# A change to a kernel

A Trainium2 kernel in Tile. Each change is traced through the code before it is run; then its result is given, and at the end why.

## The inputs

From the reference program:

~~~python
D_MODEL = 1024
BATCH = 1
SEQ = 1024
DEPTH = 2
N_MEM = 256
A_HEADS = 4
A_QK_DIM = 64
A_V_DIM = 2 * A_QK_DIM
A_QK_COLS = A_HEADS * 2 * A_QK_DIM
A_WIDTH = A_HEADS * A_V_DIM
POOL_WINDOWS = (2, 4, 8, 16)
POOL_GROUPS = len(POOL_WINDOWS)
POOL_GROUP_DIM = (D_MODEL // 2) // POOL_GROUPS
POOL_WIDTH = POOL_GROUPS * POOL_GROUP_DIM
EVEN_IN = 2 * A_QK_COLS + A_WIDTH + POOL_WIDTH
EVEN_MIX = A_WIDTH + POOL_WIDTH
CONV_WIDTH = 3
CONV_DIM = D_MODEL
X_HEADS = 4
X_HEAD_DIM = D_MODEL // X_HEADS
D_FF = 4 * D_MODEL
REL_BUCKETS = 32
REL_MAX_EXACT = REL_BUCKETS // 2
REL_MAX_DIST = 128
Q_BLOCK = 128
N_EVEN = (DEPTH + 1) // 2
N_ODD = DEPTH // 2
EPS = 1e-6
kernel_name = "hybrid_diffattn_pool_shortconv_trunk"
_drawn_inputs = setup_inputs
def setup_inputs(seed: int = 0) -> dict:
    key = jax.random.key(seed)
    ks = iter(jax.random.split(key, 32))
    f32 = jnp.float32
    def nrm(shape, scale):
        return jax.random.normal(next(ks), shape, f32) * scale
    def gain(shape):
        return 1.0 + nrm(shape, 0.02)
    return {
        "x": nrm((BATCH, SEQ, D_MODEL), 1.0),
        "mem": nrm((BATCH, N_MEM, D_MODEL), 1.0),
        "rel_bias": nrm((REL_BUCKETS, A_HEADS), 0.5),
        "mem_norm_g": gain((D_MODEL,)),
        "norm_mix_g": gain((DEPTH, D_MODEL)),
        "norm_xattn_g": gain((DEPTH, D_MODEL)),
        "norm_mlp_g": gain((DEPTH, D_MODEL)),
        "final_norm_g": gain((D_MODEL,)),
        "ab_w_in": nrm((N_EVEN, D_MODEL, EVEN_IN), D_MODEL ** -0.5),
        "ab_w_out": nrm((N_EVEN, EVEN_MIX, D_MODEL), EVEN_MIX ** -0.5),
        "lambda_q1": nrm((N_EVEN, A_QK_DIM), 0.1),
        "lambda_k1": nrm((N_EVEN, A_QK_DIM), 0.1),
        "lambda_q2": nrm((N_EVEN, A_QK_DIM), 0.1),
        "lambda_k2": nrm((N_EVEN, A_QK_DIM), 0.1),
        "subln_g": gain((N_EVEN, A_V_DIM)),
        "pool_w": nrm((N_EVEN, POOL_GROUPS, POOL_GROUP_DIM, POOL_GROUP_DIM), POOL_GROUP_DIM ** -0.5),
        "pool_scale": 1.0 + nrm((N_EVEN, POOL_WIDTH), 0.1),
        "conv_w_in": nrm((N_ODD, D_MODEL, 3 * CONV_DIM), D_MODEL ** -0.5),
        "conv_w": nrm((N_ODD, CONV_WIDTH, CONV_DIM), CONV_WIDTH ** -0.5),
        "conv_w_out": nrm((N_ODD, CONV_DIM, D_MODEL), CONV_DIM ** -0.5),
        "xattn_wq": nrm((DEPTH, D_MODEL, D_MODEL), D_MODEL ** -0.5),
        "xattn_wkv": nrm((DEPTH, D_MODEL, 2 * D_MODEL), D_MODEL ** -0.5),
        "xattn_wo": nrm((DEPTH, D_MODEL, D_MODEL), D_MODEL ** -0.5),
        "mlp_w1": nrm((DEPTH, D_MODEL, D_FF), D_MODEL ** -0.5),
        "mlp_w2": nrm((DEPTH, D_FF, D_MODEL), D_FF ** -0.5),
    }
def setup_inputs(seed=0):
    import zlib
    import numpy as np
    out = dict(_drawn_inputs(seed))
    spreads = {}
    factors = {'mem_norm_g': 8.0,
     'norm_xattn_g': 8.0,
     'final_norm_g': 8.275,
     'lambda_q1': 8.0,
     'subln_g': 4.846,
     'norm_mlp_g': 2.817}
    for name, (base, spread) in spreads.items():
        noise = np.random.default_rng([zlib.crc32(name.encode()), seed]).standard_normal(out[name].shape)
        drawn = base * np.exp(spread * noise) if base else spread * noise
        out[name] = __import__('jax').numpy.asarray(drawn.astype(out[name].dtype))
    for name, factor in factors.items():
        out[name] = (out[name] * factor).astype(out[name].dtype)
    return out
~~~

## The kernel

This version passes the check below.

~~~python
import math
from contextlib import ExitStack
import numpy as np
import concourse.bass as bass
import concourse.tile as tile
from concourse import mybir
from concourse._compat import with_exitstack
from concourse.masks import make_identity
F32 = mybir.dt.float32
F32R = mybir.dt.float32r
AF = mybir.ActivationFunctionType
ALU = mybir.AluOpType
AX = mybir.AxisListType
P = 128
D = 1024
S = 1024
KT = D // P
M = 256
H = 512
EPS = 1e-6
NEG = -1.0e30
LAMBDA_INIT = 0.8 - 0.6 * math.exp(0.0)
NSLOT = 44
WR = 4
RATE = 1.9
YGAP = 6
GROUPS = (3, 2, 1, 0)
IN_ORDER = {mybir.EngineType.PE, mybir.EngineType.Activation, mybir.EngineType.DVE}
G_MIX, G_X, G_MLP, G_FIN, G_MEM = (0, 8), (16, 24), (32, 40), 48, 56
C_CONV, C_PSC, C_SUB = 64, 88, 92
NVEC = 93
@with_exitstack
def hybrid_trunk(ctx: ExitStack, tc: tile.TileContext, xT, memT, vecs, lams, rel, onehot, negrow, invcnt,
                 w_qk0, w_in, w_out, pool_w, conv_in, conv_out, wq, wkv, wo, w1, w2, out):
    nc = tc.nc
    cp = ctx.enter_context(tc.tile_pool(name="cp", bufs=1))
    sb = ctx.enter_context(tc.tile_pool(name="sb", bufs=1))
    small = ctx.enter_context(tc.tile_pool(name="small", bufs=8))
    pp = ctx.enter_context(tc.tile_pool(name="pp", bufs=2, space=bass.MemoryType.PSUM))
    dp = ctx.enter_context(tc.tile_pool(name="dp", bufs=1, space=bass.MemoryType.DRAM))
    def slot(name, dt=F32, shape=(P, S)):
        return sb.tile(list(shape), dt, tag="A", bufs=NSLOT, name=name)
    def pair(name, shape=(P, S)):
        return slot(f"{name}h", F32R, shape), slot(f"{name}l", F32R, shape)
    def psg(name, shape=(P, S)):
        return pp.tile(list(shape), F32, tag="g", bufs=2, name=name)
    def psb(name, shape=(P, H), tag="b"):
        return pp.tile(list(shape), F32, tag=tag, bufs=2, name=name)
    def f32(t):
        return t.bitcast(F32)
    def half(h):
        return slice(h * H, (h + 1) * H)
    def cut(hi, lo, src, scale=None):
        if scale is None:
            nc.scalar.activation(hi, src, AF.Copy)
            nc.vector.tensor_sub(lo, src, f32(hi))
        else:
            nc.scalar.activation(hi, src, AF.Copy, scale=scale)
            nc.vector.scalar_tensor_tensor(lo, src, scale, f32(hi), op0=ALU.mult, op1=ALU.subtract)
    FLAT = (P, KT, P)
    order = [(FLAT, w_in[8])]
    for h in range(1, 4):
        order.append((FLAT, w_in[12 + GROUPS[h - 1]]))
        order += [(FLAT, w_in[4 * i + h]) for i in range(3)]
    order.append((FLAT, w_in[12 + GROUPS[3]]))
    for l in range(2):
        order += [((P, 2, H), wkv[l, c, kp]) for c in range(4) for kp in range(4)]
    order += [(FLAT, w_out[n]) for n in range(KT)]
    for l in range(2):
        if l == 1:
            for j in range(KT):
                order += [(FLAT, conv_in[i * KT + j]) for i in (1, 2, 0)]
            order += [(FLAT, conv_out[n]) for n in range(KT)]
        order += [(FLAT, wq[l, 2 * p], wq[l, 2 * p + 1]) for p in range(KT // 2)]
        order += [(FLAT, wo[l, n]) for n in range(KT)]
        order += [(FLAT, w1[l, 2 * p], w1[l, 2 * p + 1]) for p in range(4 * KT // 2)]
        order += [(FLAT, w2[l, c, 2 * p], w2[l, c, 2 * p + 1]) for c in range(4) for p in range(KT // 2)]
    tails = {len(order) - 1}
    raws, cuts = {}, []
    state = dict(loaded=0, held=0, group=0, unit=0, used=0)
    def w_load():
        while state["loaded"] < len(order):
            shape, *srcs = order[state["loaded"]]
            if state["held"] + len(srcs) > WR:
                return
            u = state["loaded"]
            raws[u] = []
            for i, src in enumerate(srcs):
                raw = sb.tile(list(shape), F32, tag="wr", bufs=WR, name=f"wr{u}_{i}")
                nc.sync.dma_start(raw, src)
                raws[u].append(raw)
            state["held"] += len(srcs)
            state["loaded"] += 1
    def w_cut():
        u, g = state["unit"], state["group"]
        if u >= len(order):
            return
        shape = list(order[u][0])
        raw = raws[u]
        hi = sb.tile(shape, F32R, tag="wh", bufs=2, name=f"wh{u}_{g}")
        lo = sb.tile(shape, F32R, tag="wl", bufs=2, name=f"wl{u}_{g}")
        done = False
        if len(raw) == 1:
            cut(hi, lo, raw[0])
            done = True
        else:
            a, b = raw[0], raw[1]
            if g == 0 and u in tails:
                t = sb.tile(shape, F32, tag="wt", bufs=1, name=f"wt{u}")
                raw.append(t)
                nc.vector.tensor_add(t[:, 4:], b[:, :4], b[:, 4:])
                nc.vector.tensor_sub(t[:, :4], b[:, :4], a[:, :4])
                nc.vector.tensor_sub(b[:, :4], a[:, :4], t[:, 4:])
                cut(hi, lo, a)
                nc.vector.tensor_add(a[:, 4:], a[:, 4:], b[:, :4])
            elif u in tails:
                if g < 3:
                    cut(hi, lo, raw[g])
                else:
                    cut(hi[:, :4], lo[:, :4], a[:, 4:])
                    done = True
            elif g == 0:
                t = sb.tile(shape, F32, tag="wt", bufs=1, name=f"wt{u}")
                raw.append(t)
                nc.vector.tensor_add(t[:, 4:], b[:, :4], b[:, 4:])
                nc.vector.tensor_sub(t[:, :4], a[:, :4], t[:, 4:])
                cut(hi, lo, a)
                nc.vector.tensor_sub(a[:, :4], b[:, :4], a[:, :4])
                nc.vector.tensor_add(a[:, 4:], a[:, 4:], t[:, :4])
            elif g == 1:
                cut(hi, lo, raw[2])
            elif g == 2:
                cut(hi, lo, a)
            else:
                cut(hi[:, :4], lo[:, :4], b[:, 4:])
                done = True
        cuts.append((hi, lo))
        state["group"] += 1
        if done:
            state["held"] -= min(len(raw), 2)
            state["unit"] += 1
            state["group"] = 0
            w_load()
    def w_next():
        while len(cuts) < state["used"] + 2 and state["unit"] < len(order):
            w_cut()
        state["used"] += 1
        return cuts[state["used"] - 1]
    class Act:
        def __init__(self):
            self.t = {}
        def part(self, k, i, h):
            return self.t[k][i][:, half(h)]
    class Halves(Act):
        def put(self, name, k, src):
            t = [slot(f"{name}{k}_{h}", F32R) for h in range(2)]
            self.t[k] = t
            for h in range(2):
                cut(t[h][:, :H], t[h][:, H:], src[:, half(h)])
        def part(self, k, i, h):
            return self.t[k][h][:, i * H : (i + 1) * H]
    def steps(outs, w, act, k, ks=KT):
        hi, lo = w
        for wt, i in ((hi, 0), (hi, 1), (lo, 0)):
            for h, ps in outs:
                nc.tensor.matmul(ps, wt[:, k, :], act.part(k, i, h),
                                 start=(k == 0 and wt is hi and i == 0), stop=(k == ks - 1 and wt is lo))
    def gemm(act, name, hooks=None):
        w = w_next()
        ps = psg(name)
        for k in range(KT):
            if hooks and k in hooks:
                hooks[k]()
            steps([(h, ps[:, half(h)]) for h in range(2)], w, act, k)
        return ps
    def gemm_halves(act, name, evac):
        w = w_next()
        for h in range(2):
            ps = psb(f"{name}_{h}", tag="f")
            for k in range(KT):
                steps([(h, ps)], w, act, k)
                yield
            evac(ps, h)
    SPLIT = ((0, 0, 0, True), (0, 1, 1, True), (1, 0, 0, False), (1, 1, 2, True), (2, 0, 0, False), (2, 1, 2, False),
             (3, 0, 0, False))
    ADDS = ([(0, 0)], [(0, 0)], [(0, 1)], [(1, 1)], [(1, 1)], [(0, 1)], [(1, 0)])
    TAIL = ((0, 0, 0, True), (0, 1, 1, True), (1, 0, 0, False), (3, 0, 1, True), (2, 0, 0, False), (1, 1, 2, True),
            (2, 1, 0, True))
    TAIL_ADDS = ([(0, 0)], [(0, 0)], [(0, 1)], [(1, 0)], [(1, 0), (1, 1)], [(1, 1), (0, 1)], [(0, 1)])
    class Split:
        def __init__(self, name):
            self.name, self.g = name, {}
        def group(self, g, j, raw):
            nm = f"{self.name}_{g}_{j}"
            if g < 3:
                self.g[g, j] = pair(nm)
                cut(*self.g[g, j], raw)
            else:
                t = slot(nm, F32R)
                self.g[g, j] = t[:, :H], t[:, H:]
                cut(*self.g[g, j], raw)
        def part(self, g, s, j, i):
            return self.g[g, j][i][:, s * H : (s + 1) * H]
    def combine(r0, r1, t, t4):
        nc.vector.tensor_sub(t[:, H:], r1[:, :H], r0[:, :H])
        nc.vector.tensor_sub(t[:, :H], t[:, H:], r1[:, H:])
        nc.vector.tensor_sub(r1[:, :H], r1[:, :H], r1[:, H:])
        nc.vector.tensor_add(t4, r0[:, H:], t[:, :H])
    def split_gemm(act, name, evac, hooks=None, first=False, tail=False):
        x, yz = psb(f"{name}_x", tag="f"), psg(f"{name}_yz")
        banks = x, yz[:, :H], yz[:, H:]
        ws, seen = [], set()
        nk = KT // 2
        def steps_of(i, ks):
            g, s, b, new = (TAIL if tail else SPLIT)[i]
            w = ws[i // 2]
            for j in ks:
                for n, (a, c) in enumerate(((0, 0), (0, 1), (1, 0))):
                    nc.tensor.matmul(banks[b], w[a][:, 4 * (i % 2) + j, :], act.part(g, s, j, c),
                                     start=(new and j == 0 and n == 0), stop=(j == nk - 1 and n == 2),
                                     skip_group_check=True)
        def out(i):
            with tc.high_priority():
                for n, h in (TAIL_ADDS if tail else ADDS)[i]:
                    evac(n, h, banks[(TAIL if tail else SPLIT)[i][2]], (n, h) not in seen)
                    seen.add((n, h))
        for i in range(7):
            if i % 2 == 0:
                ws.append(w_next())
            for fn in (hooks or {}).get(i, ()):
                fn()
            if first and i < 4:
                if i % 2 == 1:
                    early, late = ((0, 1), (0, 1)) if i == 1 else ((3, 2), (2, 3))
                    for q in early:
                        steps_of(q, range(nk - 1))
                    for q in late:
                        steps_of(q, range(nk - 1, nk))
                        out(q)
            else:
                steps_of(i, range(nk))
                out(i)
    def merged(*hooks):
        return {i: [f for h in hooks for f in h.get(i, ())] for i in range(7)}
    class Norm:
        def __init__(self, name, d=D):
            self.name, self.d, self.acc, self.rps = name, d, {}, {}
            self.ms = small.tile([P, KT], F32, tag="ms", name=f"{name}_ms")
            self.rcol = small.tile([P, KT], F32, tag="rcol", name=f"{name}_rcol")
            self.rbc = None
        def add(self, src, h=None):
            cs = slice(0, S) if h is None else half(h)
            if None not in self.acc:
                self.acc[None] = slot(f"{self.name}_acc")
                nc.scalar.activation(self.acc[None], src, AF.Square)
            else:
                acc, sq = self.acc[None], slot(f"{self.name}_sq")
                nc.scalar.activation(sq[:, cs], src, AF.Square)
                nc.vector.tensor_add(acc[:, cs], acc[:, cs], sq[:, cs])
        def stage1(self, halves=(0, 1)):
            for h in halves:
                acc = self.acc[None]
                ps = psb(f"{self.name}_n{h}", (P, 4, P))
                for i in range(4):
                    c = (4 * h + i) * P
                    nc.tensor.transpose(ps[:, i, :], acc[:, c : c + P], ident)
                nc.vector.tensor_reduce(self.ms[:, 4 * h : 4 * h + 4], ps, axis=AX.X, op=ALU.add)
            cs = slice(4 * halves[0], 4 * halves[-1] + 4)
            nc.vector.tensor_scalar(self.ms[:, cs], self.ms[:, cs], 1.0 / self.d, EPS, op0=ALU.mult, op1=ALU.add)
            nc.gpsimd.tensor_tensor(self.rcol[:, cs], self.ms[:, cs], mhalf[:, cs], op=ALU.pow)
        def stage2(self, halves=(0, 1)):
            if self.rbc is None:
                self.rbc = slot(f"{self.name}_rbc")
            for h in halves:
                ps = psb(f"{self.name}_b{h}", (P, 4, P))
                for i in range(4):
                    j = 4 * h + i
                    nc.tensor.transpose(ps[:, i, :], self.rcol[:, j : j + 1].to_broadcast([P, P]), ident)
                self.rps[h] = ps.rearrange("p a b -> p (a b)")
                nc.scalar.activation(self.rbc[:, half(h)], self.rps[h], AF.Copy)
    ident = cp.tile([P, P], F32, name="ident")
    make_identity(nc, ident)
    mhalf = cp.tile([P, KT], F32, name="mhalf")
    nc.gpsimd.memset(mhalf, -0.5)
    vec = cp.tile([P, NVEC], F32, name="vec")
    warm = cp.tile([P, KT], F32, name="warm")
    nc.scalar.activation(warm, mhalf, AF.Exp)
    def col(c):
        return vec[:, c : c + 1]
    toep = cp.tile([P, 4, 256], F32, name="toep")
    def bias_tile(h):
        bps = psb(f"bps{h}")
        brow = slot(f"brow{h}")
        nc.tensor.matmul(bps[:, :384], relt[:, h : h + 1].to_broadcast([P, P]), oneh[:, :384],
                         start=True, stop=True)
        nc.vector.tensor_add(brow[:, :384], bps[:, :384], oneh[:, 512:896])
        scr = dp.tile([P, 383], F32, name=f"scr{h}")
        nc.sync.dma_start(scr, brow[:, :383])
        sv = scr[:]
        nc.sync.dma_start(toep[:, h, :],
                          bass.AP(tensor=sv.tensor, offset=sv.offset + 127, ap=[[382, P], [1, 256]]))
    X = Act()
    n0 = Norm("n0")
    qk_ps = [psg("q0ps"), psg("k0ps")]
    xs = [slot(f"x{k}") for k in range(KT)]
    w0 = [slot(f"w0_{i}", F32, (P, 4, 256)) for i in range(2)]
    w0p = [pair(f"w0p{i}", (P, 4, 256)) for i in range(2)]
    relt = cp.tile([P, 4], F32, name="relt")
    oneh = slot("oneh")
    lt = cp.tile([P, 4, 64], F32, name="lt")
    icnt = cp.tile([P, 4, 16], F32, name="icnt")
    for k in range(KT):
        nc.sync.dma_start(w0[k // 4][:, k % 4, :], w_qk0[k])
        if k == 0:
            nc.sync.dma_start(vec, vecs)
            for h in range(2):
                nc.sync.dma_start(xs[k][:, half(h)], xT[k][:, half(h)])
        else:
            nc.sync.dma_start(xs[k], xT[k])
        if k == 4:
            nc.sync.dma_start(relt, rel)
            nc.sync.dma_start(oneh[:, :384], onehot)
            nc.sync.dma_start(oneh[:, 512:896], negrow.to_broadcast([P, 384]))
            nc.sync.dma_start(lt, lams.to_broadcast([P, 4, 64]))
    w_load()
    nc.sync.dma_start(icnt, invcnt.to_broadcast([P, 4, 16]))
    ps_raw = slot("ps_raw", F32, (P, 4, P))
    nc.sync.dma_start(ps_raw, pool_w)
    first = tc.manual_schedule(engines=IN_ORDER)
    first.__enter__()
    for k in range(KT):
        X.t[k] = pair(f"X{k}")
        wk = [w0p[k // 4][i][:, k % 4, :] for i in range(2)]
        cut(*wk, w0[k // 4][:, k % 4, :])
        for cs in ([half(0), half(1)] if k == 0 else [slice(0, S)]):
            cut(X.t[k][0][:, cs], X.t[k][1][:, cs], xs[k][:, cs], col(G_MIX[0] + k))
        n0.add(xs[k])
        for j in range(2):
            for a, i in ((0, 0), (0, 1), (1, 0)):
                for h in range(2):
                    nc.tensor.matmul(qk_ps[j][:, half(h)], wk[a][:, j * P : (j + 1) * P], X.part(k, i, h),
                                     start=(k == 0 and a == 0 and i == 0), stop=(k == KT - 1 and a > 0))
        if k >= KT - 2:
            w_cut()
    lp = cp.tile([P, 2, 64], F32, name="lp")
    nc.vector.tensor_mul(lp, lt[:, 0:4:2, :], lt[:, 1:4:2, :])
    ls = cp.tile([P, 2], F32, name="ls")
    nc.vector.tensor_reduce(ls, lp, axis=AX.X, op=ALU.add)
    nc.scalar.activation(ls, ls, AF.Exp)
    nlam = cp.tile([P, 1], F32, name="nlam")
    nc.vector.tensor_sub(nlam, ls[:, 1:2], ls[:, 0:1])
    nc.vector.tensor_scalar_add(nlam, nlam, -LAMBDA_INIT)
    sub_g = cp.tile([P, 1], F32, name="sub_g")
    nc.vector.tensor_scalar_mul(sub_g, col(C_SUB), 1.0 - LAMBDA_INIT)
    def scaled_half(ps, h, scale):
        t = slot("e")[:, :H]
        if scale:
            nc.vector.scalar_tensor_tensor(t, ps, scale, n0.rbc[:, half(h)], op0=ALU.mult, op1=ALU.mult)
        else:
            nc.vector.tensor_mul(t, ps, n0.rbc[:, half(h)])
        return t
    def cut_half(t2, h, t):
        cut(t2[0][:, half(h)], t2[1][:, half(h)], t)
    def q_evac(t2, scale):
        return lambda ps, h: cut_half(t2, h, scaled_half(ps, h, scale))
    def v_evac(t2):
        def run(ps, h):
            t = scaled_half(ps, h, None)
            ps2 = psb("vt", (P, 4, P))
            for i in range(4):
                nc.tensor.transpose(ps2[:, i, :], t[:, i * P : (i + 1) * P], ident)
            cut(t2[0][:, 4 * h : 4 * h + 4, :], t2[1][:, 4 * h : 4 * h + 4, :], ps2)
        return run
    def heads(h):
        return pair(f"q{h}"), pair(f"k{h}"), pair(f"v{h}", (P, KT, P))
    def evacs(qkv):
        return q_evac(qkv[0], 0.125), q_evac(qkv[1], None), v_evac(qkv[2])
    qkv = {0: heads(0)}
    def fill_v0():
        n0.stage1()
        ready, scaled = [], []
        v0 = gemm_halves(X, "v0", lambda ps, h: ready.append((ps, h)))
        for i, _ in enumerate(v0):
            if 1 <= i < 5:
                bias_tile(i - 1)
            if i == 7:
                n0.stage2()
        for h in range(2):
            for j in range(2):
                scaled.append((qkv[0][j], h, scaled_half(qk_ps[j][:, half(h)], h, 0.125 if j == 0 else None)))
                if len(scaled) == 2:
                    cut_half(*scaled.pop(0))
        cut_half(*scaled.pop(0))
        for e in ready:
            v_evac(qkv[0][2])(*e)
    def fill_qkv(h):
        qkv[h] = heads(h)
        for i, ev in enumerate(evacs(qkv[h])):
            yield from gemm_halves(X, f"qkv{h}_{i}", ev)
    fill_v0()
    first.__exit__(None, None, None)
    pw = pair("pw", (P, 4, P))
    cut(*pw, ps_raw)
    y_t, wait = {}, []
    def soon(n, fn):
        wait.append([n, fn])
    def tock():
        for e in list(wait):
            e[0] -= 1
            if e[0] <= 0:
                wait.remove(e)
                e[1]()
    def fill_u(g):
        w = 2 << g
        nm = f"u{g}"
        u = slot(f"{nm}_u")
        def ev(ps, h):
            nc.vector.tensor_mul(u[:, half(h)], ps, n0.rbc[:, half(h)])
        yield from gemm_halves(X, nm, ev)
        cur = {0: u}
        pc = {}
        def level(lvl):
            sh = 1 << lvl
            nxt = slot(f"{nm}_s{lvl}")
            nc.vector.tensor_add(nxt[:, sh:], cur[lvl][:, sh:], cur[lvl][:, : S - sh])
            nc.scalar.activation(nxt[:, :sh], cur[lvl][:, :sh], AF.Copy)
            cur[lvl + 1] = nxt
        def window():
            c, pl = cur[g + 1], slot(f"{nm}_p")
            nc.vector.tensor_mul(c[:, : w - 1], c[:, : w - 1], icnt[:, g, : w - 1])
            nc.vector.scalar_tensor_tensor(pl, c, 1.0 / w, u, op0=ALU.mult, op1=ALU.subtract)
            pc[0], pc[1] = pair(f"{nm}_p")
            cut(pc[0], pc[1], pl)
            soon(8, tail)
        def tail():
            y = slot(f"y{g}")
            y_t[g] = y
            for h in range(2):
                ps2 = psb(f"{nm}_ps2_{h}")
                for n, (a, b) in enumerate(((0, 0), (0, 1), (1, 0))):
                    nc.tensor.matmul(ps2, pw[a][:, g, :], pc[b][:, half(h)], start=(n == 0), stop=(n == 2))
                nc.scalar.activation(y[:, half(h)], ps2, AF.Copy, scale=col(C_PSC + g))
        for lvl in range(g + 1):
            soon(4 + 6 * lvl, lambda lvl=lvl: level(lvl))
        soon(4 + 6 * (g + 1), window)
    o_t = {}
    def attention():
        units = [(h, qi) for h in range(4) for qi in range(KT)]
        st = {}
        def qk(u):
            h, qi = units[u]
            q, k, _ = qkv[h]
            L = (qi + 1) * P
            nm = f"s{h}_{qi}"
            st[u] = dict(negm=small.tile([P, 2], F32, tag="negm", name=f"{nm}_negm"),
                         den=small.tile([P, 2], F32, tag="den", name=f"{nm}_den"),
                         pr=[slot(f"{nm}_p{i}") for i in range(2)])
            ps = [psg(f"{nm}_{m}") for m in range(2)]
            for m in range(2):
                st[u]["ps", m] = ps[m]
            c0 = 0
            while c0 < L:
                c1 = c0 + min(max(L - c0, 256), 512)
                for n, (a, b) in enumerate(((0, 0), (0, 1), (1, 0))):
                    for m in range(2):
                        rows = slice(64 * m, 64 * m + 64)
                        nc.tensor.matmul(ps[m][:, c0:c1], q[a][rows, qi * P : (qi + 1) * P], k[b][rows, c0:c1],
                                         start=(n == 0), stop=(n == 2))
                c0 = c1
        def soft(u, m):
            h, qi = units[u]
            L = (qi + 1) * P
            s = st[u]
            ps = s["ps", m]
            lo_c = max(L - 256, 0)
            nc.vector.tensor_add(ps[:, lo_c:L], ps[:, lo_c:L], toep[:, h, 256 - (L - lo_c) :])
            nc.vector.tensor_reduce(s["negm"][:, m : m + 1], ps[:, :L], axis=AX.X, op=ALU.max, negate=True)
            nc.scalar.activation(s["pr"][m][:, :L], ps[:, :L], AF.Exp, bias=s["negm"][:, m : m + 1],
                                 accum_out=s["den"][:, m : m + 1])
        def mix(u):
            h, qi = units[u]
            L = (qi + 1) * P
            s = st[u]
            pr = s["pr"]
            rden = small.tile([P, 2], F32, tag="rden", name=f"rden{u}")
            nc.vector.reciprocal(rden, s["den"])
            nc.vector.tensor_mul(rden[:, 1:2], rden[:, 1:2], nlam)
            nc.scalar.activation(pr[0][:, :L], pr[0][:, :L], AF.Copy, scale=rden[:, 0:1])
            nc.vector.scalar_tensor_tensor(pr[0][:, :L], pr[1][:, :L], rden[:, 1:2], pr[0][:, :L],
                                           op0=ALU.mult, op1=ALU.add)
        at = {}
        def turn(u):
            h, qi = units[u]
            p, j = qi // 2, qi % 2
            cs = slice(j * P, (j + 1) * P)
            if j == 0:
                at[h, p] = [pair(f"at{h}_{p}_{g}", (P, 4, 256)) for g in range(p // 2 + 1)]
            a = at[h, p]
            for g in range(len(a)):
                n = min(4, qi + 1 - 4 * g)
                if n <= 0:
                    continue
                tp = psb(f"tp{u}_{g}", (P, 4, P))
                for i in range(n):
                    ki = 4 * g + i
                    nc.tensor.transpose(tp[:, i, :], st[u]["pr"][0][:, ki * P : (ki + 1) * P], ident)
                cut(a[g][0][:, :n, cs], a[g][1][:, :n, cs], tp[:, :n, :])
            if j == 0:
                kz = qi + 1
                for i in range(2):
                    nc.gpsimd.memset(f32(a[kz // 4][i][:, kz % 4, cs]), 0.0)
            del st[u]
        def pv(h, p):
            if p == 0:
                o_t[h] = slot(f"o{h}")
            a, v = at.pop((h, p)), qkv[h][2]
            po = psb(f"po{h}_{p}")
            last = 2 * p + 1
            for ki in range(last + 1):
                for n, (i, j) in enumerate(((0, 0), (0, 1), (1, 0))):
                    nc.tensor.matmul(po[:, :256], v[i][:, ki, :], a[ki // 4][j][:, ki % 4, :],
                                     start=(ki == 0 and n == 0), stop=(ki == last and n == 2))
            nc.scalar.activation(o_t[h][:, p * 256 : (p + 1) * 256], po[:, :256], AF.Copy)
        pend = []
        def later(n, fn):
            pend.append([n, fn])
        def tick():
            for e in list(pend):
                e[0] -= 1
                if e[0] <= 0:
                    pend.remove(e)
                    e[1]()
        def sub_ln(h):
            sn = Norm(f"sub{h}", P)
            sn.add(o_t[h])
            def fin():
                sn.stage2()
                nc.vector.scalar_tensor_tensor(o_t[h], o_t[h], sub_g, sn.rbc, op0=ALU.mult, op1=ALU.mult)
            def mid():
                sn.stage1()
                later(2, fin)
            later(1, mid)
        def pv_last(h):
            pv(h, 3)
            sub_ln(h)
        def cost(u):
            return 1.0 + 5.0 * (units[u][1] + 1) / KT
        qk(0)
        yield 0, cost(0) / 3
        soft(0, 0)
        soft(0, 1)
        yield 0, cost(0) / 3
        for u in range(len(units)):
            h, qi = units[u]
            nx = u + 1 < len(units)
            yield u, cost(u) / 3
            if nx:
                qk(u + 1)
            mix(u)
            tick()
            yield u, cost(u) / 3
            if nx:
                soft(u + 1, 0)
            turn(u)
            if nx:
                soft(u + 1, 1)
            if qi % 2 == 1:
                later(1, (lambda h=h: pv_last(h)) if qi == 7 else (lambda h=h, p=qi // 2: pv(h, p)))
            yield u, cost(u) / 3
        while pend:
            yield len(units), 2.0
            tick()
    mem = {}
    def mem_load():
        mem["raw"] = [slot(f"mem{i}", F32, (P, 4, M)) for i in range(2)]
        for i in range(2):
            nc.sync.dma_start(mem["raw"][i], memT[i])
    def mem_parts():
        mh = mem["raw"]
        acc = slot("macc", F32, (P, 2, M))
        x = [pair(f"mem{i}", (P, 4, M)) for i in range(2)]
        mem["x"] = [x[0][0], x[1][0]], [x[0][1], x[1][1]]
        def squares(i):
            msq = slot(f"msq{i}", F32, (P, 4, M))
            nc.scalar.activation(msq, mh[i], AF.Square)
            nc.vector.tensor_reduce(acc[:, i, :], msq.rearrange("p k m -> p m k"), axis=AX.X, op=ALU.add)
        def parts(k):
            i, kk = k // 4, k % 4
            cut(x[i][0][:, kk, :], x[i][1][:, kk, :], mh[i][:, kk, :], col(G_MEM + k))
        def rms():
            nc.vector.tensor_add(acc[:, 0, :], acc[:, 0, :], acc[:, 1, :])
            ps = psb("mnps", (P, 4, P))
            for i in range(2):
                nc.tensor.transpose(ps[:, i, :], acc[:, 0, i * P : (i + 1) * P], ident)
            ms = small.tile([P, KT], F32, tag="ms", name="mms")
            nc.vector.tensor_reduce(ms[:, :2], ps[:, :2, :], axis=AX.X, op=ALU.add)
            nc.vector.tensor_scalar(ms[:, :2], ms[:, :2], 1.0 / D, EPS, op0=ALU.mult, op1=ALU.add)
            mem["r"] = cp.tile([P, 2], F32, name="rm")
            nc.gpsimd.tensor_tensor(mem["r"], ms[:, :2], mhalf[:, :2], op=ALU.pow)
        for k in range(KT):
            soon(4 + k, lambda k=k: parts(k))
        for i in range(2):
            soon(13 + 2 * i, lambda i=i: squares(i))
        soon(18, rms)
    kvd = {}
    def fill_kv(l):
        pend = []
        for c in range(4):
            nm = f"kv{l}_{c}"
            ps = [psb(f"{nm}_ps{mt}", tag="f") for mt in range(2)]
            for kp in range(4):
                w = w_next()
                for kk in range(2):
                    k = 2 * kp + kk
                    for mt in range(2):
                        for n, (i, j) in enumerate(((0, 0), (0, 1), (1, 0))):
                            nc.tensor.matmul(ps[mt], mem["x"][i][k // 4][:, k % 4, mt * P : (mt + 1) * P],
                                             w[j][:, kk, :],
                                             start=(k == 0 and n == 0), stop=(k == KT - 1 and n == 2))
                        yield
                if kp == 0:
                    for fn in pend:
                        fn()
                    pend = []
            d = dp.tile([P, S], F32, name=f"{nm}_d")
            kvd[l, c] = d
            t = slot(f"{nm}_t", F32, (P, 2, H))
            for mt in range(2):
                nc.scalar.activation(t[:, mt, :], ps[mt], AF.Copy, scale=mem["r"][:, mt : mt + 1])
            if c < 2:
                def fin(nm=nm, t=t, d=d):
                    t2 = slot(f"{nm}_t2", F32, (P, 4, M))
                    for jj in range(2):
                        tp = psb(f"{nm}_tp{jj}", (P, 2, M))
                        for j in range(2):
                            for mt in range(2):
                                nc.tensor.transpose(tp[:, j, mt * P : (mt + 1) * P],
                                                    t[:, mt, (2 * jj + j) * P : (2 * jj + j + 1) * P], ident)
                        nc.scalar.activation(t2[:, 2 * jj : 2 * jj + 2, :], tp, AF.Copy)
                    nc.scalar.dma_start(d, t2.rearrange("p a b -> p (a b)"))
                pend.append(fin)
            else:
                nc.scalar.dma_start(d, t.rearrange("p a b -> p (a b)"))
    def chain():
        for h in range(1, 4):
            yield from fill_u(GROUPS[h - 1])
            if h == 3:
                mem_load()
            yield from fill_qkv(h)
        mem_parts()
        yield from fill_u(GROUPS[3])
        yield from fill_kv(0)
    fill = chain()
    done = 0
    def run_fill(n):
        nonlocal done
        for _ in range(n):
            if next(fill, "end") == "end":
                return False
            tock()
            done += 1
        return True
    per_head = 4 * 2 * KT
    credit = 0.0
    for u, w in attention():
        if u % KT == KT - 1 and u // KT < 3:
            run_fill(max(0, (u // KT + 1) * per_head - done))
        credit += w * RATE
        n = int(credit)
        credit -= n
        run_fill(n)
    while run_fill(1):
        pass
    while wait:
        tock()
    Y = Halves()
    for i, _ in enumerate(fill_kv(1)):
        if i % YGAP == 0 and i // YGAP < KT:
            k = (0, 1, 2, 4, 5, 6, 7, 3)[i // YGAP]
            Y.put("Y", k, o_t[k] if k < 4 else y_t[k - 4])
    hd = {n: xT[n] for n in range(KT)}
    def h_load(n, name):
        t = slot(f"{name}h{n}")
        nc.sync.dma_start(t, hd[n])
        return t
    def h_store(n, t, name):
        hd[n] = dp.tile([P, S], F32, name=f"{name}hd{n}")
        nc.scalar.dma_start(hd[n], t)
    def operand(nx, n, t, g_col, name):
        nx.t[n] = pair(f"{name}_x{n}")
        cut(*nx.t[n], t, col(g_col + n))
    def residual(act, g_col, name, split=False):
        nx, nn = (Split(f"{name}_x") if split else Act()), Norm(name)
        ahead = [h_load(0, name), h_load(1, name)]
        r = [None, None]
        for n in range(KT):
            t = ahead.pop(0)
            if n + 2 < KT:
                ahead.append(h_load(n + 2, name))
            if split and n % 2 == 0:
                r = [slot(f"{name}_r{n}_{h}") for h in range(2)]
            j = n // 2
            def scaled(h):
                nc.scalar.activation(r[h][:, half(n % 2)], t[:, half(h)], AF.Copy, scale=col(g_col + n))
            if split and n == KT - 1:
                w, ps = w_next(), psg(f"{name}_{n}")
                for h in range(2):
                    for k in range(KT):
                        steps([(h, ps[:, half(h)])], w, act, k)
                    nc.vector.tensor_add(t[:, half(h)], t[:, half(h)], ps[:, half(h)])
                    scaled(h)
                    if h == 0:
                        nx.group(0, j, r[0])
                        nn.add(t[:, half(h)], h)
                    else:
                        w_cut()
            else:
                ps = gemm(act, f"{name}_{n}")
                nc.vector.tensor_add(t, t, ps)
                if split:
                    for h in range(2):
                        scaled(h)
                    if n % 2 == 1:
                        nx.group(0, j, r[0])
                else:
                    operand(nx, n, t, g_col, name)
                nn.add(t)
            if split and n % 2 == 1:
                tt, t4 = (slot(f"{name}_t{i}_{j}") for i in range(2))
                combine(r[0], r[1], tt, t4[:, :H])
                nx.group(1, j, tt)
                if n < KT - 1:
                    nx.group(2, j, r[1])
                    nx.group(3, j, t4[:, :H])
            if split and n == KT - 1:
                nx.late = {2: [lambda: nx.group(2, j, r[1])], 3: [lambda: nn.add(t[:, half(1)], 1)],
                           4: [lambda: nx.group(3, j, t4[:, :H]), lambda: h_store(n, t, name)]}
            else:
                h_store(n, t, name)
        return nx, nn
    X, nrm = residual(Y, G_X[0], "X1", split=True)
    def cross(l, X, nrm, g_next, name):
        kvp = {}
        def kv_get(c):
            for cc, sh in ((c, (P, 4, M)), (2 + c, (P, 2, H))):
                t = slot(f"{name}kv{cc}", F32, sh)
                nc.sync.dma_start(t.rearrange("p a b -> p (a b)"), kvd[l, cc])
                kvp[cc] = pair(f"{name}kv{cc}", sh)
                nc.scalar.activation(kvp[cc][0], t, AF.Copy)
                nc.vector.tensor_sub(kvp[cc][1], t, f32(kvp[cc][0]))
        rc = small.tile([P, KT], F32, tag="rc16", name=f"{name}_rc16")
        Q = Act()
        def query(p, hooks):
            r = [slot(f"{name}q{p}_r{n}") for n in range(2)]
            for n in range(2):
                Q.t[2 * p + n] = pair(f"{name}q{2 * p + n}")
            def evac(n, h, ps, new):
                q, d = [x[:, half(h)] for x in Q.t[2 * p + n]], r[n][:, half(h)]
                if (n, h) == (1, 0):
                    cut(*q, ps)
                elif new:
                    nc.scalar.activation(d, ps, AF.Copy)
                else:
                    nc.vector.tensor_add(d, d, ps)
                    if (n, h) == (1, 1):
                        cut(*q, d)
                    elif h == 1:
                        cut(*Q.t[2 * p], r[0])
            split_gemm(X, f"{name}q{p}", evac, hooks, first=(p == 0))
        def divide():
            nc.vector.tensor_scalar_mul(rc, nrm.rcol, 1.0 / 16.0)
        units = [(h, th) for h in range(4) for th in range(2)]
        st, O = {}, {}
        class OA:
            def part(self, k, i, h):
                return O[k // 2, h][i][:, k % 2, :]
        def score(u):
            h, th = units[u]
            nm = f"{name}s{u}"
            Kp = kvp[h // 2]
            ps = psg(nm, (P, 4, M))
            for i in range(4):
                ti = 4 * th + i
                for d in range(2):
                    for n, (a, b) in enumerate(((0, 0), (0, 1), (1, 0))):
                        nc.tensor.matmul(ps[:, i, :], Q.t[2 * h + d][a][:, ti * P : (ti + 1) * P],
                                         Kp[b][:, 2 * (h % 2) + d, :],
                                         start=(d == 0 and n == 0), stop=(d == 1 and n == 2))
            mx = small.tile([P, 4], F32, tag="mx", name=f"{nm}_mx")
            nc.vector.tensor_reduce(mx, ps, axis=AX.X, op=ALU.max, negate=True)
            nc.vector.tensor_mul(mx, mx, rc[:, 4 * th : 4 * th + 4])
            den = small.tile([P, 4], F32, tag="den4", name=f"{nm}_den")
            pr = slot(f"{nm}_p", F32, (P, 4, M))
            for i in range(4):
                nc.scalar.activation(pr[:, i, :], ps[:, i, :], AF.Exp, bias=mx[:, i : i + 1],
                                     scale=rc[:, 4 * th + i : 4 * th + i + 1], accum_out=den[:, i : i + 1])
            st[u] = pr, den
        def norm_p(u):
            pr, den = st[u]
            rd = small.tile([P, 4], F32, tag="rd4", name=f"{name}rd{u}")
            nc.vector.reciprocal(rd, den)
            for i in range(4):
                nc.vector.tensor_scalar_mul(pr[:, i, :], pr[:, i, :], rd[:, i : i + 1])
        def turn(u):
            pr, _ = st[u]
            pt = pair(f"{name}pt{u}", (P, 2, H))
            for mb in range(2):
                tp = psb(f"{name}tp{u}_{mb}")
                for i in range(4):
                    nc.tensor.transpose(tp[:, i * P : (i + 1) * P], pr[:, i, mb * P : (mb + 1) * P], ident)
                cut(pt[0][:, mb, :], pt[1][:, mb, :], tp)
            st[u] = pt
        def pv(u):
            h, th = units[u]
            pt, Vp = st.pop(u), kvp[2 + h // 2]
            O[h, th] = pair(f"{name}o{u}", (P, 2, H))
            for d in range(2):
                po = psb(f"{name}po{u}_{d}", tag="f")
                c0 = (h % 2) * 256 + d * P
                for mb in range(2):
                    for n, (i, j) in enumerate(((0, 0), (0, 1), (1, 0))):
                        nc.tensor.matmul(po, Vp[i][:, mb, c0 : c0 + P], pt[j][:, mb, :],
                                         start=(mb == 0 and n == 0), stop=(mb == 1 and n == 2))
                cut(O[h, th][0][:, d, :], O[h, th][1][:, d, :], po)
        n = len(units)
        for p, hooks in enumerate((merged(X.late, {5: [nrm.stage1]}), {1: [divide]}, {},
                                   {2: [lambda: kv_get(0)], 4: [lambda: kv_get(1)], 6: [lambda: score(0)]})):
            query(p, hooks)
        norm_p(0)
        for u in range(n + 1):
            if u + 1 < n:
                score(u + 1)
            if u >= 1:
                pv(u - 1)
            if u < n:
                turn(u)
            if u + 1 < n:
                norm_p(u + 1)
        return residual(OA(), g_next, f"{name}o", split=True)
    def with_norm(nrm):
        return [{5: nrm.stage1}, {1: nrm.stage2}]
    def mlp(l, X, nrm, g_next, name):
        gd = {}
        b0 = lambda: nrm.rbc[:, :H].unsqueeze(1).to_broadcast([P, 2, H])
        b1 = lambda: nrm.rbc[:, H:].unsqueeze(1).to_broadcast([P, 2, H])
        def squares(t, b):
            v = t.rearrange("p (a b) -> p a b", a=2)
            nc.vector.scalar_tensor_tensor(v, v, 0.0, b(), op0=ALU.max, op1=ALU.mult)
            nc.scalar.activation(t, t, AF.Square)
        def up(p, hooks):
            nm = f"{name}a{p}"
            r = [slot(f"{nm}_r{h}") for h in range(2)]
            def evac(n, h, ps, new):
                d = r[h][:, n * H : (n + 1) * H]
                if new and (n, h) != (1, 0):
                    nc.scalar.activation(d, ps, AF.Copy)
                elif new:
                    nc.vector.tensor_copy(d, ps)
                else:
                    nc.vector.tensor_add(d, d, ps)
            split_gemm(X, nm, evac, hooks, first=(p == 0))
            x = []
            def sums():
                x.extend(slot(f"{nm}_t{i}") for i in range(2))
                combine(r[0], r[1], x[0], x[1][:, :H])
            def store():
                gd[p] = [dp.tile([P, S if g < 3 else H], F32, name=f"{nm}_d{g}") for g in range(4)]
                for d, t in zip(gd[p], (r[0], x[0], r[1], x[1][:, :H])):
                    nc.scalar.dma_start(d, t)
            return {1: [lambda: squares(r[1], b1)], 2: [lambda: squares(r[0], b0)], 3: [sums], 5: [store]}
        A = [Split(f"{name}A{c}") for c in range(4)]
        raw = {}
        def fetch(c, g, js=range(KT // 2)):
            def run():
                for j in js:
                    t = slot(f"{name}f{c}_{g}_{j}")
                    raw[c, g, j] = t if g < 3 else t[:, :H]
                    nc.sync.dma_start(raw[c, g, j], gd[4 * c + j][g])
            return run
        def ready(c, g, js=range(KT // 2)):
            def run():
                for j in js:
                    A[c].group(g, j, raw.pop((c, g, j)))
            return run
        def prepare(c, left):
            if left == 3:
                return {1: [fetch(c, 0, (0, 1))], 4: [ready(c, 0, (0,))], 5: [ready(c, 0, (1,))]}
            if left == 2:
                return {1: [fetch(c, 0, (2, 3))], 4: [ready(c, 0, (2,))], 5: [ready(c, 0, (3,))]}
            if left == 1:
                return {2: [fetch(c, 1)], 4: [fetch(c, 2)], 5: [ready(c, 1, (0,))], 6: [ready(c, 1, (1, 2)), fetch(c, 3)]}
            return {0: [ready(c, 1, (3,))], 1: [ready(c, 2, (0,))], 2: [ready(c, 2, (1, 2))],
                    3: [ready(c, 2, (3,))], 4: [ready(c, 3)]} if left == 0 else {}
        rest, ahead = merged(X.late, {5: [nrm.stage1], 6: [nrm.stage2]}), []
        for p in range(2 * KT):
            if p == 2 * KT - 1:
                ahead.extend(h_load(i, f"{name}b0") for i in range(2))
            rest = up(p, merged(rest, prepare(0, 2 * KT - p)))
        late = {5: rest[1], 6: rest[2]}, {2: rest[3], 4: rest[5]}
        rest = {}
        nx, nn = Act(), Norm(f"{name}b")
        fin = g_next is None
        for c in range(4):
            for p in range(KT // 2):
                t, ahead = ahead, []
                tail = fin and c == 3 and p == KT // 2 - 1
                def look():
                    q = (c, p + 1) if p < KT // 2 - 1 else (c + 1, 0)
                    if q[0] < 4:
                        ahead.extend(h_load(2 * q[1] + i, f"{name}b{q[0]}") for i in range(2))
                def squares_of(n, h):
                    return lambda: nn.add(t[n][:, half(h)], h)
                def evac(n, h, ps, new):
                    d = t[n][:, half(h)]
                    nc.vector.tensor_add(d, d, ps)
                todo = [rest, {1: [look]}]
                if p == 0:
                    todo.append(prepare(c, 0))
                elif c < 3:
                    todo.append(prepare(c + 1, KT // 2 - p))
                if c == 0 and p < 2:
                    todo.append(late[p])
                if tail:
                    todo.append({3: [squares_of(0, 0)], 5: [squares_of(1, 0)], 6: [squares_of(1, 1), lambda: nn.stage1((0,))]})
                split_gemm(A[c], f"{name}b{c}_{p}", evac, merged(*todo), tail=tail)
                def keep(t=t, p=p, c=c):
                    for i in range(2):
                        h_store(2 * p + i, t[i], f"{name}b{c}")
                def done(i, t=t, p=p):
                    def run():
                        n = 2 * p + i
                        if fin:
                            hd[n] = t[i]
                        else:
                            operand(nx, n, t[i], g_next, f"{name}b")
                        nn.add(t[i])
                    return run
                if c < 3:
                    rest = {2: [keep]}
                elif tail:
                    hd.update({2 * p + i: t[i] for i in range(2)})
                    squares_of(0, 1)()
                    rest = {}
                else:
                    rest = {1: [done(0)], 2: [done(1)], 4: [] if fin else [keep]}
        for fns in merged(rest).values():
            for fn in fns:
                fn()
        return nx, nn
    def conv_mixer(X, nrm, g_next, name):
        hooks = with_norm(nrm)
        Y = Halves()
        for j in range(KT):
            nm = f"{name}{j}"
            psc = gemm(X, f"{nm}c", hooks.pop(0) if hooks else None)
            cg, z = slot(f"{nm}_cg"), slot(f"{nm}_z")
            if nrm.rbc is not None:
                nc.vector.tensor_mul(cg, psc, nrm.rbc)
            psx = gemm(X, f"{nm}x", hooks.pop(0) if hooks else None)
            if j == 0:
                nc.vector.tensor_mul(cg, psc, nrm.rbc)
            nc.vector.tensor_mul(z, psx, nrm.rbc)
            nc.vector.tensor_mul(z, z, cg)
            y = slot(f"{nm}_y")
            nc.scalar.activation(y, z, AF.Copy, scale=col(C_CONV + 16 + j))
            nc.vector.scalar_tensor_tensor(y[:, 1:], z[:, : S - 1], col(C_CONV + 8 + j), y[:, 1:],
                                           op0=ALU.mult, op1=ALU.add)
            nc.vector.scalar_tensor_tensor(y[:, 2:], z[:, : S - 2], col(C_CONV + j), y[:, 2:],
                                           op0=ALU.mult, op1=ALU.add)
            nc.vector.tensor_mul(y, y, nrm.rbc)
            psb_ = gemm(X, f"{nm}b")
            nc.vector.tensor_mul(y, y, psb_)
            Y.put(f"{nm}g", j, y)
        return residual(Y, g_next, f"{name}o", split=True)
    X, nrm = cross(0, X, nrm, G_MLP[0], "c0")
    X, nrm = mlp(0, X, nrm, G_MIX[1], "m0")
    X, nrm = conv_mixer(X, nrm, G_X[1], "cv")
    X, nrm = cross(1, X, nrm, G_MLP[1], "c1")
    _, fn = mlp(1, X, nrm, None, "m1")
    SHARED = (4, 5)
    def scaled_out(k, h):
        f = hd[k][:, half(h)]
        if k in SHARED:
            nc.gpsimd.tensor_mul(f, f, fn.rbc[:, half(h)])
        else:
            nc.vector.scalar_tensor_tensor(f, f, col(G_FIN + k), fn.rps[h], op0=ALU.mult, op1=ALU.mult)
        (nc.sync if k % 2 else nc.scalar).dma_start(out[k][:, half(h)], f)
    for k in SHARED:
        nc.scalar.activation(hd[k], hd[k], AF.Copy, scale=col(G_FIN + k))
    fn.stage2((0,))
    for k in (4, 0, 1, 2):
        scaled_out(k, 0)
    fn.stage1((1,))
    for k in (3, 6, 7, 5):
        scaled_out(k, 0)
    fn.stage2((1,))
    for k in (4, 0, 1, 2, 5, 3, 6, 7):
        scaled_out(k, 1)
def _layout(inp):
    a = {n: np.asarray(v) for n, v in inp.items()}
    def tiles(w):
        k, n = w.shape[-2:]
        v = w.reshape(w.shape[:-2] + (k // P, P, n // P, P))
        return np.moveaxis(v, (-2, -3, -4), (-4, -3, -2))
    def cols(v):
        return v.reshape(-1, P).T
    g = {}
    g["xT"] = a["x"][0].T.reshape(KT, P, S)
    g["memT"] = a["mem"][0].T.reshape(2, 4, P, M).transpose(0, 2, 1, 3)
    g["vecs"] = np.concatenate(
        [cols(a["norm_mix_g"]), cols(a["norm_xattn_g"]), cols(a["norm_mlp_g"]), cols(a["final_norm_g"]),
         cols(a["mem_norm_g"]), cols(a["conv_w"]), cols(a["pool_scale"]), cols(a["subln_g"])], axis=1)
    g["lams"] = np.stack([a["lambda_q1"][0], a["lambda_k1"][0], a["lambda_q2"][0], a["lambda_k2"][0]])[None]
    g["rel"] = np.concatenate([a["rel_bias"], np.zeros((P - 32, 4), np.float32)])
    n = np.arange(256)
    big = 16 + (np.log(np.maximum(n, 1).astype(np.float32) / 16) / math.log(8.0) * 16).astype(np.int32)
    bucket = np.where(n < 16, n, np.minimum(big, 31))
    oh = np.zeros((P, 384), np.float32)
    j = np.arange(256)
    oh[bucket[255 - j], j] += 1.0
    oh[31, j] -= 1.0
    g["onehot"] = oh
    ng = np.zeros((1, 384), np.float32)
    ng[0, 256:] = NEG
    g["negrow"] = ng
    ic = np.zeros((1, 4, 16), np.float32)
    for i in range(4):
        w = 2 << i
        ic[0, i, : w - 1] = w / np.arange(1, w, dtype=np.float32)
    g["invcnt"] = ic
    g["w_qk0"] = np.concatenate([a["ab_w_in"][0][:, i * H : i * H + P] for i in range(2)], axis=1).reshape(KT, P, 256)
    g["w_in"] = tiles(a["ab_w_in"][0])
    g["w_out"] = tiles(a["ab_w_out"][0])
    g["pool_w"] = a["pool_w"][0].transpose(1, 0, 2)
    g["conv_in"] = tiles(a["conv_w_in"][0])
    g["conv_out"] = tiles(a["conv_w_out"][0])
    g["wkv"] = a["xattn_wkv"].reshape(2, 4, 2, P, 4, H).transpose(0, 4, 1, 3, 2, 5)
    g["wo"] = tiles(a["xattn_wo"])
    halves = [0, 2, 4, 6, 1, 3, 5, 7]
    g["wq"] = tiles(a["xattn_wq"])[..., halves, :]
    g["w1"] = tiles(a["mlp_w1"])[..., halves, :]
    g["w2"] = tiles(a["mlp_w2"].reshape(2, 4, D, D))[..., halves, :]
    names = ("xT memT vecs lams rel onehot negrow invcnt w_qk0 w_in w_out pool_w conv_in conv_out "
             "wq wkv wo w1 w2").split()
    return {n: np.ascontiguousarray(g[n]) for n in names}
def kernel(**inputs):
    import concourse.bacc as _bacc
    from concourse.bass_utils import run_bass_kernel_spmd as _run
    nc = _bacc.Bacc("TRN2", target_bir_lowering=False, num_devices=1, dynamic_dma_scratch_size=1024)
    arrays, args = {}, []
    for name, a in _layout(inputs).items():
        arrays[f"in_{name}_dram"] = a
        args.append(nc.dram_tensor(f"in_{name}_dram", a.shape, mybir.dt.from_np(a.dtype), kind="ExternalInput").ap())
    args.append(nc.dram_tensor("out_0_dram", (KT, P, S), F32, kind="ExternalOutput").ap())
    with tile.TileContext(nc) as tc:
        hybrid_trunk(tc, *args)
    r = _run(nc, [arrays], core_ids=[0])
    got = r.results[0]["out_0_dram"]
    return np.ascontiguousarray(got.reshape(D, S).T).reshape(1, S, D)
~~~

## The check

Each version is built for the chip and then run in the instruction-level simulator with its race detector on. The run must end, and the outputs must be finite and agree with the reference within bounds. A version can fail by a data race, a semaphore race, a deadlock, NaN or inf, wrong values, a read of memory that it has not written, or a refusal by the build. The simulator fills memory that was never written with NaN and refuses most reads of bytes that still belong to an earlier tile. Tile gives a tile its slot at its first write; tiles of one tag take their slots in the order in which the code first writes them, while other ready work may be reordered; a deadlock over slots is found when the kernel is built.

## Change 1, to the kernel above

~~~diff
--- before.py
+++ after.py
@@ -24,6 +24,7 @@
 WR = 4
 RATE = 1.9
 YGAP = 6
+MEM_AT = 32
 GROUPS = (3, 2, 1, 0)
 IN_ORDER = {mybir.EngineType.PE, mybir.EngineType.Activation, mybir.EngineType.DVE}
 G_MIX, G_X, G_MLP, G_FIN, G_MEM = (0, 8), (16, 24), (32, 40), 48, 56
@@ -598,10 +599,10 @@
             mem["r"] = cp.tile([P, 2], F32, name="rm")
             nc.gpsimd.tensor_tensor(mem["r"], ms[:, :2], mhalf[:, :2], op=ALU.pow)
         for k in range(KT):
-            soon(4 + k, lambda k=k: parts(k))
+            soon(2 + 3 * k, lambda k=k: parts(k))
         for i in range(2):
-            soon(13 + 2 * i, lambda i=i: squares(i))
-        soon(18, rms)
+            soon(13 + 12 * i, lambda i=i: squares(i))
+        soon(32, rms)
     kvd = {}
     def fill_kv(l):
         pend = []
@@ -646,8 +647,10 @@
             yield from fill_u(GROUPS[h - 1])
             if h == 3:
                 mem_load()
-            yield from fill_qkv(h)
-        mem_parts()
+            for i, _ in enumerate(fill_qkv(h)):
+                if h == 3 and i == MEM_AT:
+                    mem_parts()
+                yield
         yield from fill_u(GROUPS[3])
         yield from fill_kv(0)
     fill = chain()
~~~

### Trace

1. The hunks, in order.
- Hunk 1 adds `MEM_AT = 32`.
- Hunk 2 changes the `soon` delays in `mem_parts`: `parts(k)` at 2+3k, `squares(i)` at 13+12i, `rms` at 32. It touches the emission time of writes to the pairs `x` (tag "A"), `acc`, `msq` (tag "A"), a tag "b" PSUM tile, a tag "ms" tile and `mem["r"]`.
- Hunk 3 calls `mem_parts()` inside `fill_qkv(3)` at i = 32 instead of after it. The five `slot` calls (acc and two pairs) move earlier. No engine, operand or shape changes.

2. Yield count. `gemm_halves` yields 2 × 8 = 16 times, `fill_qkv` 48 times, `fill_u` 16 times, which gives 64 per head and agrees with `per_head = 4 * 2 * KT`. The new loop yields once per inner yield, so `done` and the `run_fill` arithmetic are unchanged. The `for` also resumes `fill_qkv` past its last yield, so the last `evac(ps, 1)` is still emitted before `fill_u(GROUPS[3])`. Numbering yields from 1: h=1 covers 1–64, h=2 covers 65–128, u1 covers 129–144, qkv3 index i is yield 145+i, u0 covers 193–208, and `fill_kv(0)` begins at 209.

3. Firing times. `run_fill` calls `tock()` after each `next`. `mem_parts()` runs just before yield 177, so the tock of yield 177 is tick 1, and `soon(n)` fires after yield 176+n.
- parts 0..7: n = 2, 5, 8, 11, 14, 17, 20, 23, giving yields 178, 181, 184, 187, 190, 193, 196, 199.
- squares(0): 189. squares(1): n = 25, yield 201.
- rms: yield 208.

In the old order `mem_parts()` ran while producing yield 193, so parts fired at 196..203, squares at 205 and 207, and rms at 210.

4. Is `mem["raw"]` loaded first? `mem_load()` is emitted between yields 144 and 145, and `mh = mem["raw"]` is read at 177. The name exists, and Tile orders the two DMAs before the cuts.

5. Are all parts written before `fill_kv(0)` reads `mem["x"][i][k // 4][:, k % 4, ...]`? The first such matmul is emitted while producing yield 209. The last part fires at 199 and writes `x[1][*][:, 3, :]`. All eight k slices of hi and lo precede the reads.

6. Order inside the norm. `squares(0)` writes `acc[:, 0, :]` at 189, `squares(1)` writes `acc[:, 1, :]` at 201, and `rms` reads both at 208. `mem["r"]` is first read in `scale=mem["r"][:, mt : mt + 1]` after the 16 yields of c = 0, while producing yield 225. The writer is emitted 17 yields ahead of it.

7. Collisions with the pooling callbacks. `fill_u(1)` registers its callbacks when it is resumed after yield 144, so tick 1 is yield 145: levels at 148 and 154, window at 160, and tail at 168 (`for e in list(wait)` does not count down the entry added in the same tock). All are finished before 177. `fill_u(0)` registers at tick 1 = yield 209: level 212, window 218, tail 226. No mem callback shares a tock with these. Before the change, rms at 210 fell between that registration and the level.

8. PSUM. `rms` takes `psb("mnps")`, tag "b", bufs=2. It writes with two transposes and reads with `tensor_reduce` in the same callback. A tock runs only at a yield of `attention()` or after it ends, and `turn`, `pv`, `stage1` and `v_evac` finish their reads of "b" tiles before returning. `stage2` keeps `self.rps`, but in `sub_ln` only `sn.rbc` is read afterwards. No "b" tile waits on a later-emitted reader, so the rotation cannot form a cycle. Tag "f" is used as before.

9. Tag "ms", bufs=8. `Norm.__init__` makes one per norm, written in `stage1` and last read by the `pow` in the same function. `mms` has the same short life. The count of live tiles stays far below 8.

10. Tag "A", 44 slots, is the one resource under more load. Could the earlier pairs exhaust it? The first task is to place yields 177–201 in attention. The credit per head is the sum of (1 + 5(qi+1)/8) = 8 + 22.5 = 30.5, times 1.9 = 57.95. The lead-in adds about 2. For u = 7 the line `run_fill(max(0, (u // KT + 1) * per_head - done))` forces done to 64 at its first yield. Before that, done is about 2 + 46.55 = 48. Three yields then add 11.4, giving about 75.
 - Head 1: 75 + 46.5 = 122, forced to 128 at u = 15, then about 139.
 - Head 2: cumulative credit after qi = 0..6 is 3.1, 7.4, 12.8, 19.5, 27.3, 36.3, 46.6. Yield 177 falls early in qi = 6 (u = 22), done reaches about 186, is forced to 192 at u = 23, then goes to about 203.

11. Live count around yield 190–192, new order.
 - Standing tiles: X pairs 16, `n0.rbc` 1, `pw` 2, y3/y2/y1 3, o0, o1 and o2 3, qkv[2] 6, qkv[3] 6, mem raw 2. Total 39.
 - That figure leaves little room, so each entry needs checking. `ps_raw`, `oneh`, `xs` and `w0` are released earlier, and `sub` tiles of head 1 are finished. `pw` is still read by the tail of u0 at 226. v3 is first written by its evac after yield 184, since the third gemm covers 177–192.
 - Attention on top: `pr` of u = 23, 2 tiles, written by `soft(23)` at the end of u = 22. `at[2, 3]`, made in `turn(22)` with `p // 2 + 1` = 2 pairs, adds 4. That gives 45.

12. That count exceeds 44 without any new tile, so the passing code contradicts it, and it has to be resolved. With RATE and the order of step 10, at the first yields of u = 23 the emitted program holds `at[2, 3]` until `pv_last(2)` in u = 24 and q2, k2 only until `qk(23)`. `qk(23)` was emitted during u = 22, so q2 and k2 (4 tiles) are free. The corrected baseline at u = 23 is 41, with a transient `slot("e")` making 42.

13. Additions of the new order. At 178 come `x[0]` hi and lo (+2), at 189 `msq0` (transient) and `acc` (+1), and at 190 `x[1]` (+2). `mh[0]` is released after squares(0) (−1).
 - At 190: 41 + 2 + 1 + 2 − 1 = 45.
 - `mh[1]` stays until 201, `pr` of u = 23 until `mix(23)` and `turn(23)`, `at` and v2 until `pv_last`, and X until u0 ends at 208. All of these are emitted after 192.
 - `u0_u` at the evac after 200 adds one more.
 - Yields 187–192 are emitted in the forced run at the first yield of u = 23, before `mix(23)`.

14. Can reordering help? Tiles of one tag are first written in code order. `x[1]` lo needs a 45th slot while 44 are held. `mix(23)` allocates no "A" tile and depends on `den`, `pr` and `nlam`, which was written long before, so as ready work it may be moved ahead. It reads `pr[1]` for the last time, which frees one slot. `turn(23)` writes into the existing `at` tiles and uses "b" tiles, which are in code order behind v3's `vt`. The h = 0 `vt` came at 185, and the h = 1 `vt` at 193 needs an "e" slot after `x[1]`. With `pr[1]` free the count is 44, and "e" would be the 45th.
 - Other releases are needed. `qk(24)` reads q3, which stays live. `pv(2, 2)` was queued at u = 21 and ran in u = 22, so its tiles are gone. `parts(5..7)` can run early, but `mh[1]` waits for `squares(1)`, which needs `msq1`, a later slot.
 - `turn(23)` would free `pr[0]`, but its `tp` follows `vt` in tag order, and `vt` needs "e".

15. Recheck of the 41: 16 + 1 + 2 + 3 + 3 + 2 (v2) + 6 + 2 + 2 + 4 = 41. Each entry has a reader emitted later, and none of those readers can be freed early except `mix(23)`. At squares(0) the count is 41 + 2 + msq + acc = 45, which is 44 after `mix(23)`. Then `msq0` and `mh[0]` are released, giving 42. `x[1]` then brings it to 44, and "e" needs 45. That reading counts `pr[1]` correctly: 41 − 1 + 2 + 1 − 1 + 2 = 44. No slot remains for "e".

16. Weighing. Data order and operands close in steps 4–9. The slot count gives a cycle: "e" of v3's second half waits for an "A" slot, and the next release needs `turn(23)`, whose "b" tile is ordered after the `vt` that reads "e". The margin is a single slot and depends on the placement in step 10. The forecast is a slot deadlock found at build.

Verdict before the run: it deadlocks (chance of passing: 33 in 100).

### Result

The version deadlocked.

~~~text
DeadlockException: Deadlock detected!
Tile e_2499 (needed by I-2500, InstTensorTensor from kernel.py::361) is waiting for a slot of tag 'A' of pool 'sb' (bufs=44); all of that tag's slots are held by X0h_137, X0l_138, X1h_159, X1l_160, X2h_180, X2l_181, X3h_201, X3l_202, X4h_222, X4l_223, X5h_243, X5l_244, X6h_264, X6l_265, X7h_291, X7l_292, at2_3_0h_2431, at2_3_0l_2432, at2_3_1h_2433, at2_3_1l_2434, k3h_1988, k3l_1989, macc_2358, mem0h_2359, mem0l_2360, mem1_1983, mem1h_2361, mem1l_2362, n0_rbc_401, o0_615, o1_1346, o2_2045, pwh_474, pwl_475, q3h_1986, q3l_1987, s2_7_p0_2373, v2h_1291, v2l_1292, v3h_1990, v3l_1991, y1_2263, y2_16 [cut]
Tile wh15_0_2716 (needed by I-2718, InstActivation from kernel.py::56) is waiting for a slot of tag 'wh' of pool 'sb' (bufs=2); all of that tag's slots are held by wh13_0_2348, wh14_0_2509.
Tile wr19_0_2720 (needed by I-2721, InstDMACopy from kernel.py::91) is waiting for a slot of tag 'wr' of pool 'sb' (bufs=4); all of that tag's slots are held by wr15_0_1996, wr16_0_2176, wr17_0_2352, wr18_0_2513.
Tile u0_1_2584 (needed by I-2585, InstMatmult from kernel.py::167) is waiting for a slot of tag 'f' of pool 'pp' (bufs=2); all of that tag's slots are held by qkv3_2_1_2467, u0_0_2515.
Tile s3_1_0_2604 (needed by I-2606, InstMatmult from kernel.py::468) is waiting for a slot of tag 'g' of pool 'pp' (bufs=2); all of that tag's slots are held by s3_0_0_2536, s3_0_1_2537.
If the tiles on a line above must be live at the same time, raise bufs= for their tag or give some of them another tag.
  line 1058, in kernel: with tile.TileContext(nc) as tc:
~~~

## Why change 1 failed

Another version passed the same check. Against the failing version:

~~~diff
--- before.py
+++ after.py
@@ -24,7 +24,7 @@
 WR = 4
 RATE = 1.9
 YGAP = 6
-MEM_AT = 32
+MEM_AT = 40
 GROUPS = (3, 2, 1, 0)
 IN_ORDER = {mybir.EngineType.PE, mybir.EngineType.Activation, mybir.EngineType.DVE}
 G_MIX, G_X, G_MLP, G_FIN, G_MEM = (0, 8), (16, 24), (32, 40), 48, 56
~~~

Tag "A" has `NSLOT = 44` slots, and tiles of one tag are first written in code order. The message gives the exhaustion and the code gives the cycle.

With `MEM_AT = 32`, `soon(n)` fires after fill yield 176+n: `parts(0)` at 178, `squares(0)` at 189, `parts(4)` at 190. The `slot("e")` for v3's second half comes at yield 193, before `mix(23)` and `turn(23)`. By then 41 standing tiles, less raw mem0 and `pr[1]` (the holders lack `s2_7_p1`, so `mix(23)`, which needs no "A" slot, ran ahead), plus `macc` and two mem pairs, make 41 − 2 + 1 + 4 = 44. The message prints 43 holders before the cut; y3 is likely the 44th. `e_2499` needs a 45th slot.

`s2_7_p0` is freed only by `turn(23)`, whose `tp` follows `vt` in tag "b" order, and `vt` reads "e". That link is likely; the message does not name it. The `wh`, `wr`, `f` and `g` lines wait behind "e". In the original kernel the first write by `mem_parts` came at 196, so "e" was at most the 42nd tile.

`MEM_AT = 40` moves `squares(0)` to 197 and `parts(4)` to 198, past "e", which becomes the 43rd tile, or the 44th with `pr[1]` still held. That cures the cycle, with a thin margin.

On a chip. The build stops while the instructions are being ordered, so no program exists and nothing reaches a chip.

The trace in hindsight. Steps 14 and 15 decided it: 41 − 1 + 2 + 1 − 1 + 2 = 44, with "e" as the waiter. The printed holders agree with that list, with `s2_7_p0` held and its partner gone.

Step 11's "That gives 45" counted q2 and k2; the value is 41, as step 12 corrected. Step 8's "the rotation cannot form a cycle" holds for tag "b" alone, but the order `vt` before `tp` is likely a link of this cycle, as step 14 says.

The result settles step 16's doubt about placement: the credit recount gives done = 186 after u = 22, and yields 187–196 are emitted before `mix(23)`.

To carry over. When a change moves tile writes earlier inside an interleaved emission schedule, place them against the other stream and count the live tiles of the shared tag at each later first write. If the tag is full, check whether the releasing instruction sits behind the waiting tile through another tag's write order.
